# Two residual blocks: gated spatial mixing, then dilated rotary attention with gating

A Trainium2 kernel in Tile, and a series of changes to it. Each change is traced through the code, then its result is given.

Each input projection is a `Chunk` of seven Strassen-style products, and each `mm3` of a product runs three matmuls on hi and lo halves. The second block emits its chunks through `pipeline` and `drive`. `drive` counts one tick of `now` per `mm3`, four per task, and slips attention units in from `side` and merge steps in from `slow`. TensorE keeps the order of the code there because of `manual_schedule`; the other engines are ordered by Tile's dependencies and by the slots of tags such as `u`, `qk`, `mo` and `mw`. V, Q and K pass through `qk` tiles, attention results go to the DRAM tiles `od` and `sd`, and `merge` combines the three dilations. At the end `fill` and the last loop run the output matmuls from `YL` and `WO`, and the result is normalised and added to `x1d`.

## The inputs

The reference program's inputs, by name, type and shape:

~~~text
x: float32 [1, 1024, 1024]
norm_pre: float32 [2, 1024]
norm_post: float32 [2, 1024]
a_w_in: float32 [1, 1024, 6144]
a_ln_g: float32 [1, 2048]
a_ln_b: float32 [1, 2048]
a_w_s: float32 [1, 8, 128, 128]
a_b_s: float32 [1, 8, 128]
a_w_out: float32 [1, 2048, 1024]
b_w_in: float32 [1, 1024, 10240]
b_w_out: float32 [1, 1024, 1024]
~~~

## The kernel

This version passes the check below. Parts that the changes do not touch are left out, as marked.

~~~python
from collections import deque
from contextlib import ExitStack
from itertools import chain
import concourse.bass as bass
import concourse.tile as tile
from concourse import mybir
from concourse._compat import with_exitstack
from concourse.masks import make_identity
F32 = mybir.dt.float32
F32R = mybir.dt.float32r
AF = mybir.ActivationFunctionType
ALU = mybir.AluOpType
P = 128
T = 1024
D = 1024
NT = T // P
NK = D // P
GW = 2048
NG = 8
HD = 64
RATE = 0.125
WAIT = 16
SOON = 300
SLOW = 4
RATE2 = 1.0
RATE3 = 0.16
RMS_EPS = 1e-6
LN_EPS = 1e-5
@with_exitstack
def trunk_kernel(
    ctx: ExitStack,
# ... lines 32 to 49 left out
):
    nc = tc.nc
    const = ctx.enter_context(tc.tile_pool(name="const", bufs=1))
    hpool = ctx.enter_context(tc.tile_pool(name="hpool", bufs=1))
    wp = ctx.enter_context(tc.tile_pool(name="wp", bufs=1))
    dram = ctx.enter_context(tc.tile_pool(name="dram", bufs=1, space=bass.MemoryType.DRAM))
    ps = ctx.enter_context(tc.tile_pool(name="ps", bufs=1, space=bass.MemoryType.PSUM))
    ident = const.tile([P, P], F32, name="ident")
    make_identity(nc, ident)
    nhalf = const.tile([P, 8], F32, name="nhalf")
    nc.vector.memset(nhalf, -0.5)
    x1d = dram.tile([T, D], F32, name="x1d")
    vd = [dram.tile([T, 256], F32, name=f"vd{g}") for g in range(NG)]
    yad = [dram.tile([P, T], F32, name=f"yad{c}") for c in range(16)]
    ybd = [dram.tile([P, T], F32, name=f"ybd{c}") for c in range(6)]
    od = [[[dram.tile([P, T], F32, name=f"od{q}_{pr}_{g}") for g in range(3)] for pr in range(2)] for q in range(4)]
    sd = [[dram.tile([T, 12], F32, name=f"sd{q}_{pr}") for pr in range(2)] for q in range(4)]
    wd = [[dram.tile([3, 2, T], F32, name=f"wd{q}_{pr}") for pr in range(2)] for q in range(4)]
    PSB = {"mm": 3, "s": 2, "t": 2, "o": 1}
    def psum(tag, shape, name):
        return ps.tile(shape, F32, tag=tag, bufs=PSB[tag], name=name)
    def mm3(pso, l_hi, l_lo, r_hi, r_lo, start, stop, chained=False):
        nc.tensor.matmul(out=pso, lhsT=l_hi, rhs=r_hi, start=start, stop=False, skip_group_check=chained)
        nc.tensor.matmul(out=pso, lhsT=l_hi, rhs=r_lo, start=False, stop=False, skip_group_check=chained)
        nc.tensor.matmul(out=pso, lhsT=l_lo, rhs=r_hi, start=False, stop=stop, skip_group_check=chained)
    def add(out, a, b, eng=None):
        (eng or nc.vector).tensor_tensor(out=out, in0=a, in1=b, op=ALU.add)
    def sub(out, a, b, eng=None):
        (eng or nc.vector).tensor_tensor(out=out, in0=a, in1=b, op=ALU.subtract)
    def mul(out, a, b, eng=None):
        (eng or nc.vector).tensor_tensor(out=out, in0=a, in1=b, op=ALU.mult)
    def split(hi, lo, src, lo_eng=None):
        nc.scalar.copy(out=hi, in_=src)
        sub(lo, src, hi.bitcast(F32), lo_eng)
    def rstd_of(pool, sq, name, given=None):
        ms = pool.tile([P, 1], F32, tag="ms", name=f"ms_{name}", bufs=4) if pool else given[:, 0:1]
        add(ms, sq[:, 0:1], sq[:, 1:2])
        nc.vector.tensor_scalar(out=ms, in0=ms, scalar1=1.0 / D, scalar2=RMS_EPS, op0=ALU.mult, op1=ALU.add)
        r = pool.tile([P, 1], F32, tag="rstd", name=f"rstd_{name}", bufs=4) if pool else given[:, 1:2]
        nc.gpsimd.tensor_tensor(out=r, in0=ms, in1=nhalf[:, 0:1], op=ALU.pow)
        return r
    def squares(pool, sq, dh, src, name, junk=None):
        if junk is None:
            junk = pool.tile([P, 512], F32, tag="junk", bufs=1, name=f"jk_{name}_{dh}")
        nc.scalar.activation(out=junk, in_=src, func=AF.Square, accum_out=sq[:, dh:dh + 1])
    def new_ops(name, which=range(1, 8), ops=None):
        his, los = ops or ({}, {})
        for i in which:
            his[i] = hpool.tile([P, 4, 512], F32R, tag=f"ohi{i}", name=f"{name}_hi{i}")
            los[i] = hpool.tile([P, 4, 512], F32R, tag=f"olo{i}", name=f"{name}_lo{i}")
        return his, los
    flip = [0]
    def put_op(ops, i, a, t, name):
        flip[0] ^= 1
        pt = psum("s" if flip[0] else "t", [P, 4, P], f"pt_{name}_{i}")
        for j in range(4):
            nc.tensor.transpose(out=pt[:, j, :], in_=a[:, j * P:(j + 1) * P], identity=ident)
        split(ops[0][i][:, :, t * P:(t + 1) * P], ops[1][i][:, :, t * P:(t + 1) * P], pt)
    def put_top(ops, h0, t, name):
        put_op(ops, 1, h0[:, 0:512], t, name)
        put_op(ops, 2, h0[:, 512:1024], t, name)
    def put_rest(pool, ops, h0, h1, t, name, first):
        a11, a12, a21, a22 = h0[:, 0:512], h0[:, 512:1024], h1[:, 0:512], h1[:, 512:1024]
        s1 = pool.tile([P, 512], F32, tag="sums", bufs=2, name=f"sums_{name}")
        add(s1, a21, a22)
        sub(a21, a11, a21, first)
        sub(a11, s1, a11, nc.gpsimd)
        sub(a12, a12, a11, nc.gpsimd)
        for i, a in ((4, a22), (5, s1), (7, a21), (6, a11), (3, a12)):
            put_op(ops, i, a, t, name)
    HALVES = (slice(0, 512), slice(512, 1024))
    def norm_rows(pool, h, xt, gb, name):
        sq = pool.tile([P, 2], F32, tag="sqn", name=f"sqn_{name}", bufs=4)
        for dh in range(2):
            squares(pool, sq, dh, xt[:, HALVES[dh]], name)
        r = rstd_of(pool, sq, name)
        for hs_ in HALVES:
            nc.vector.scalar_tensor_tensor(out=h[:, hs_], in0=xt[:, hs_], scalar=r, in1=gb[:, hs_], op0=ALU.mult, op1=ALU.mult)
    def wtile(pool, tag, shape, dt, name):
        return pool.tile(shape, dt, tag=tag, bufs=WBUF[id(pool)][tag], name=name)
    WBUF = {id(wp): {"wraw": 5, "wt": 3, "whi": 4, "wlo": 4}}
    class Right:
        def __init__(self, pool, src, shape, name):
            self.pool, self.src, self.shape, self.name = pool, src, shape, name
            self.b, self.raws, self.ops = {}, {}, {}
        def load(self):
            for j in (0, 2, 1, 3):
                self.b[j] = wtile(self.pool, "wraw", self.shape, F32, f"wb{j}_{self.name}")
                nc.sync.dma_start(out=self.b[j], in_=self.src(j))
        def only(self, i):
            j = {1: 0, 2: 2}[i]
            self.raws = {i: wtile(self.pool, "wraw", self.shape, F32, f"we{j}_{self.name}")}
            nc.sync.dma_start(out=self.raws[i], in_=self.src(j))
            self.get(i)
        def sums(self):
            b11, b12, b21, b22 = (self.b[j] for j in range(4))
            t1, t2, t4 = (wtile(self.pool, "wt", self.shape, F32, f"wt{j}_{self.name}") for j in (1, 2, 4))
            sub(t1, b12, b11, nc.gpsimd)
            sub(t2, b22, t1, nc.gpsimd)
            sub(b12, b22, b12, nc.gpsimd)
            sub(t4, b21, t2, nc.gpsimd)
            self.raws = {1: b11, 6: t2, 2: b21, 7: b12, 5: t1, 4: t4, 3: b22}
        def get(self, i):
            hi = wtile(self.pool, "whi", self.shape, F32R, f"whi{i}_{self.name}")
            lo = wtile(self.pool, "wlo", self.shape, F32R, f"wlo{i}_{self.name}")
            split(hi, lo, self.raws[i])
            self.ops[i] = (hi, lo)
    class Chunk:
        def __init__(self, name, tags, new, rights, product, consume, out=lambda th, ct: None, done=None, hooks=None):
            self.name, self.tags, self.new, self.rights = name, tags, new, rights
            self.product, self.consume, self.out, self.done = product, consume, out, done
            self.hooks = hooks or {}
            self.J = range(len(tags) // 3)
            self.loaded, self.ready = False, set()
        def load(self):
            if not self.loaded:
                self.loaded = True
                for w in self.rights:
                    w.load()
                for w in self.rights:
                    w.sums()
        def early(self, i):
            self.ready.add(i)
            for w in self.rights:
                w.only(i)
        def prep(self, i):
            if i not in self.ready:
                self.load()
                self.ready.add(i)
                for w in self.rights:
                    w.get(i)
        def banks(self, n):
            k = len(self.J)
            return [psum(t, [P, 512], f"p{n}{j}_{self.name}") for j, t in enumerate(self.tags[n * k:n * k + k])]
        def news(self, nm):
            return [self.new(f"{nm}_{j}_{self.name}") for j in self.J]
        def each(self, f, *lists):
            for j in self.J:
                f(*(x[j] for x in lists))
        def copied(self, nm, p):
            c = self.news(nm)
            self.each(lambda o, a: nc.scalar.copy(out=o, in_=a), c, p)
            return c
        def run(self, i):
            if i == 1:
                self.pb = self.banks(0)
            elif i == 2:
                self.pa = self.banks(1)
            elif i == 5:
                self.pc = self.banks(2)
            p = self.pa if i == 2 else self.pc if i in (5, 3) else self.pb
            yield from self.product(self, i, p, i in (1, 2, 5))
            if i == 1:
                self.s1 = self.copied("s1", p)
            elif i == 2:
                c = self.out(0, 0) or self.s1
                self.each(add, c, p, self.s1)
                self.consume(0, 0, c)
            elif i == 6:
                self.x1 = self.copied("x1", p)
            elif i == 7:
                x2 = self.copied("x2", p)
                c = self.out(1, 1) or x2
                self.each(add, c, self.pc, x2)
                self.consume(1, 1, c)
            elif i == 4:
                c = self.out(1, 0)
                if c:
                    self.each(lambda o, a: nc.scalar.copy(out=o, in_=a), c, p)
                self.consume(1, 0, c or p)
            elif i == 3:
                c = self.out(0, 1) or self.x1
                self.each(add, c, p, self.x1)
                self.consume(0, 1, c)
                if self.done:
                    self.done()
            if i in self.hooks:
                self.hooks[i]()
    def in_turn(chunks, early=False, banks=5):
        out, n = [], 0
        if early:
            a, b = chunks[:2]
            out = [(a, 1), (a, 2), (b, 1), (b, 2), (a, 6), (a, 5), (a, 7), (b, 6), (a, 4)]
            out += [(a, 3), (b, 5), (b, 7)] if banks == 3 else [(b, 5), (a, 3), (b, 7)]
            n = 2
        for c, last in zip(chunks[n:], [chunks[n - 1] if n else None, *chunks[n:]]):
            if banks == 3:
                out += [(c, 1), (last, 4), (last, 3), (c, 6), (c, 2), (c, 5), (c, 7)]
            else:
                out += [(c, 1), (last, 4), (c, 2), (last, 3), (c, 6), (c, 5), (c, 7)]
        out += [(chunks[-1], 4), (chunks[-1], 3)]
        return [(c, i) for c, i in out if c]
    def pipeline(tasks, ahead, then=()):
        full = [*tasks, *then]
        at = 0
        for n, (c, i) in enumerate(tasks):
            while at < min(len(full), n + ahead + 1):
                full[at][0].prep(full[at][1])
                at += 1
            for d, _ in full[at:at + 2]:
                d.load()
            yield from c.run(i)
    def proj_t(src, ops, new, name, consume, tags=("mm",) * 3, **more):
        w = Right(wp, lambda j: src[:, j], [P, 4, P], name)
        def product(chunk, i, pp, first):
            whi, wlo = w.ops[i]
            for k in range(4):
                mm3(pp[0], whi[:, k, :], wlo[:, k, :], ops[0][i][:, k, :], ops[1][i][:, k, :], first and k == 0, k == 3, True)
                yield
        if "out" in more:
            out = more.pop("out")
            more["out"] = lambda th, ct: [out(th, ct)]
        return Chunk(name, tags, new, [w], product, lambda th, ct, a: consume(th, ct, a[0]), **more)
    def run(gen):
        for _ in gen:
            pass
    actx = ExitStack()
    stp = actx.enter_context(tc.tile_pool(name="stp", bufs=1, reuse_waits="tile"))
    stats = stp.tile([P, NT, NG, 6], F32, name="stats")
    mv = stp.tile([P, NT, 2], F32, name="mv")
    lrs = stp.tile([P, NT], F32, name="lrs")
    lms = stp.tile([P, NT], F32, name="lms")
    aops = new_ops("a", (1, 2))
    with ExitStack() as vctx:
        vp = vctx.enter_context(tc.tile_pool(name="vp", bufs=1, reuse_waits="tile"))
        WBUF[id(vp)] = {"wraw": 4, "wt": 3, "whi": 3, "wlo": 3}
        sp = vctx.enter_context(tc.tile_pool(name="sp", bufs=1, reuse_waits="tile"))
        gb = sp.tile([P, D], F32, name="gb")
        row = {}
        a11 = sp.tile([P, 4, 512], F32, name="a11")
        def stand_in(tag, name):
            return hpool.tile([P, 4, 512], F32, tag=tag, name=name)
# ... lines 282 to 284 left out
        def newv(n):
            return vp.tile([P, 512], F32, tag="vu", bufs=11, name=f"v_{n}")
        def fast(out, a, b, op):
            nc.vector.scalar_tensor_tensor(out=out, in0=a, scalar=1.0, in1=b, op0=ALU.mult, op1=op)
        def load_row(t):
            row[t] = sp.tile([P, D], F32, tag="row", bufs=4, name=f"row{t}")
            nc.sync.dma_start(out=row[t], in_=x[t * P:(t + 1) * P, :])
        def norm_row(t):
            sq = sp.tile([P, 2], F32, tag="sq", bufs=4, name=f"sqa_{t}")
            junk = squared[:, t % 2 * 2:t % 2 * 2 + 2, :].rearrange("p a b -> p (a b)")
            nc.scalar.activation(out=junk, in_=row[t], func=AF.Square, accum_out=sq[:, 0:1])
            nc.vector.tensor_scalar(out=sq[:, 0:1], in0=sq[:, 0:1], scalar1=1.0 / D, scalar2=RMS_EPS, op0=ALU.mult, op1=ALU.add)
            nc.gpsimd.tensor_tensor(out=sq[:, 1:2], in0=sq[:, 0:1], in1=nhalf[:, 0:1], op=ALU.pow)
            for hs_ in HALVES:
                nc.vector.scalar_tensor_tensor(out=row[t][:, hs_], in0=row[t][:, hs_], scalar=sq[:, 1:2], in1=gb[:, hs_], op0=ALU.mult, op1=ALU.mult)
        def turn_row(t):
            th, ts = t // 4, slice(t % 4 * P, t % 4 * P + P)
            for ch in range(2):
# ... lines 303 to 309 left out
                nc.scalar.copy(out=kept[th][ch][:, :, ts], in_=pt)
        def put(i, src, eng=None):
            new_ops("a", (i,), aops)
            for j in range(4):
                hi, lo = aops[0][i][:, j, :], aops[1][i][:, j, :]
                nc.scalar.copy(out=hi, in_=src[:, j, :])
                if eng:
                    sub(lo, src[:, j, :], hi.bitcast(F32), eng)
                else:
                    fast(lo, src[:, j, :], hi.bitcast(F32), ALU.subtract)
        def v_weights(cv):
            return [Right(pool, lambda j, kh=kh: wv[cv, kh, :, j], [P, 2, 256], f"v{cv}{kh}") for kh, pool in enumerate((wp, vp))]
        def v_chunk(cv):
            wk = v_weights(cv)
            def product(chunk, i, pp, first):
                for j in range(2):
                    for jj in range(2):
                        ts = slice((2 * j + jj) * P, (2 * j + jj + 1) * P)
                        for k in range(4):
                            whi, wlo = wk[k // 2].ops[i]
                            mm3(pp[j][:, jj * 256:jj * 256 + 256], aops[0][i][:, k, ts], aops[1][i][:, k, ts], whi[:, k % 2, :], wlo[:, k % 2, :], first and jj == k == 0, k == 3, True)
                return ()
# ... lines 332 to 366 left out
        def each(op, out, l, r):
            for j in range(4):
                fast(out[:, j, :], l[:, j, :], r[:, j, :], op)
# ... lines 370 to 391 left out
    yp = actx.enter_context(tc.tile_pool(name="yp", bufs=1, reuse_waits="tile"))
    with ExitStack() as uctx:
        ap = uctx.enter_context(tc.tile_pool(name="ap", bufs=1, reuse_waits="tile"))
        def newa(n):
            return ap.tile([P, 512], F32, tag="u", bufs=13, name=f"a_{n}")
        AT = ("mm", "t", "mm")
        def uz_chunks(g):
            us, got = {}, {}
            def fetch():
                v = ap.tile([P, NT, 256], F32, tag="v", bufs=2, name=f"v{g}")
                nc.sync.dma_start(out=v, in_=vd[g].rearrange("(b p) c -> p b c", p=P))
                lgb = ap.tile([P, 256], F32, tag="lgb", bufs=2, name=f"lgb{g}")
                lbb = ap.tile([P, 256], F32, tag="lbb", bufs=2, name=f"lbb{g}")
                nc.sync.dma_start(out=lgb, in_=lng[g].partition_broadcast(P))
                nc.sync.dma_start(out=lbb, in_=lnb[g].partition_broadcast(P))
                ws = ap.tile([P, P], F32, tag="ws", bufs=2, name=f"ws{g}")
                nc.sync.dma_start(out=ws, in_=wst[g])
                nc.gpsimd.affine_select(out=ws, in_=ws, pattern=[[1, P]], compare_op=ALU.is_ge, fill=0.0, base=0, channel_multiplier=-1)
                bb = ap.tile([P, P], F32, tag="bb", bufs=2, name=f"bb{g}")
                nc.sync.dma_start(out=bb, in_=bsp[g].partition_broadcast(P))
                got.update(v=v, lgb=lgb, lbb=lbb, ws=ws, bb=bb)
            def normalise():
                v = got["v"]
                for t in range(NT):
                    nc.vector.tensor_scalar(out=v[:, t, :], in0=v[:, t, :], scalar1=mv[:, t, 0:1], scalar2=lrs[:, t:t + 1], op0=ALU.subtract, op1=ALU.mult)
                mul(v, v, got["lgb"].unsqueeze(1).broadcast_to([P, NT, 256]))
                add(v, v, got["lbb"].unsqueeze(1).broadcast_to([P, NT, 256]))
            def u_out(th, ct, c):
                o = newa(f"u10_{g}") if (th, ct) == (1, 0) else c
                nc.scalar.activation(out=o, in_=c, func=AF.Gelu)
                us[th, ct] = o
            def z_out(th, ct, c):
                v, ws, bb = got["v"], got["ws"], got["bb"]
                sz = newa(f"z10_{g}") if (th, ct) == (1, 0) else c
                nc.scalar.activation(out=sz, in_=c, func=AF.Silu)
                psv = psum("s", [P, 4, P], f"psv_{g}_{ct}_{th}")
                for j in range(4):
                    nc.tensor.matmul(out=psv[:, j, :], lhsT=v[:, 4 * th + j, ct * P:ct * P + P], rhs=ws, start=True, stop=True)
                sv = newa(f"sv_{g}_{ct}_{th}")
                add(sv.rearrange("p (n t) -> p n t", t=P), psv, bb.unsqueeze(1).broadcast_to([P, 4, P]))
                mul(sz, sz, us[th, ct], nc.gpsimd)
                mul(sv, sv, sz)
                nc.sync.dma_start(out=yad[2 * g + ct][:, th * 512:th * 512 + 512], in_=sv)
# ... lines 435 to 439 left out
    WK = 9
    bops = new_ops("b")
    with ExitStack() as octx:
        op = octx.enter_context(tc.tile_pool(name="op", bufs=1, reuse_waits="tile"))
        gpb = op.tile([P, D], F32, name="gpb")
        nc.sync.dma_start(out=gpb, in_=gpost[0].partition_broadcast(P))
        g1b = op.tile([P, D], F32, name="g1b")
# ... lines 447 to 449 left out
        def wout_unit(tiles, dh):
            nm = f"{dh}_{tiles[0]}_{len(tiles)}"
            ds_ = slice(dh * 512, dh * 512 + 512)
            h0, h1 = tiles[0] // 4, tiles[-1] // 4 + 1
            nt = len(tiles) // (h1 - h0)
            po = {}
            for t in tiles:
                turn[0] = (turn[0] + 1) % 4
                po[t] = psum("mm" if turn[0] else "o", [P, 512], f"po_{dh}_{t}")
                if t not in yts:
                    yts[t] = op.tile([P, D], F32, tag="wk", bufs=WK, name=f"yt_{t}")
                    sq2[t] = op.tile([P, 2], F32, tag="sq2", bufs=8, name=f"sq2_{t}")
            for c in range(16):
                wr = wtile(wp, "wraw", [P, 512], F32, f"wr_{nm}_{c}")
                nc.sync.dma_start(out=wr, in_=woa[c, dh])
                oh = wtile(wp, "whi", [P, 512], F32R, f"oh_{nm}_{c}")
                ol = wtile(wp, "wlo", [P, 512], F32R, f"ol_{nm}_{c}")
                split(oh, ol, wr)
                yr = yp.tile([P, h1 - h0, nt, P], F32, tag="yr", bufs=4, name=f"yr_{nm}_{c}")
                t0 = tiles[0] % 4 * P
                nc.sync.dma_start(out=yr.rearrange("p h n t -> p h (n t)"), in_=yad[c].rearrange("p (h t) -> p h t", h=2)[:, h0:h1, t0:t0 + nt * P])
                yh = yp.tile([P, len(tiles), P], F32R, tag="yh", bufs=3, name=f"yh_{nm}_{c}")
                yl = yp.tile([P, len(tiles), P], F32R, tag="yl", bufs=3, name=f"yl_{nm}_{c}")
                split(yh, yl, yr.rearrange("p h n t -> p (h n) t"))
                for n, t in enumerate(tiles):
                    mm3(po[t], yh[:, n, :], yl[:, n, :], oh, ol, c == 0, c == 15)
            for t in tiles:
                squares(op, sq2[t], dh, po[t], f"o{t}")
                mul(yts[t][:, ds_], po[t], gpb[:, ds_])
        def post(t):
            r = rstd_of(op, sq2[t], f"pa_{t}")
            xt = op.tile([P, D], F32, tag="wk", bufs=WK, name=f"xr_{t}")
            nc.sync.dma_start(out=xt, in_=x[t * P:(t + 1) * P, :])
            for hs_ in HALVES:
                nc.vector.scalar_tensor_tensor(out=xt[:, hs_], in0=yts[t][:, hs_], scalar=r, in1=xt[:, hs_], op0=ALU.mult, op1=ALU.add)
            nc.sync.dma_start(out=x1d[t * P:(t + 1) * P, :], in_=xt)
            norm_rows(op, yts[t], xt, g1b, f"b{t}")
            hs[t] = yts[t]
            if t < 4:
                put_top(bops, hs[t], t, f"b{t}")
            else:
                put_rest(op, bops, hs[t - 4], hs[t], t - 4, f"b{t - 4}", nc.vector)
        wout_unit((0, 1, 4, 5), 0)
        wout_unit((0, 1, 4, 5), 1)
        for t in (0, 4, 1, 5):
            post(t)
        wout_unit((2, 3, 6, 7), 0)
        wout_unit((2, 3), 1)
# ... lines 498 to 504 left out
    bp = bctx.enter_context(tc.tile_pool(name="bp", bufs=1, reuse_waits="tile"))
    def toks(a, g, b0, nb):
        if g == 0:
            return a[:, b0 * P:(b0 + nb) * P]
        if g == 1:
            n = b0 % 2
            return a.rearrange("p (l r) -> p r l", r=4)[:, b0 // 2, n * P:(n + nb) * P]
        return a.rearrange("p (l r) -> p r l", r=8)[:, b0, :]
    RUNS = (1, 4, 8)
    def by_token(a, g):
        return a if g == 0 else a.rearrange("p (l r) -> p r l", r=RUNS[g])
    def by_block(a, g):
        return a if g == 0 else a.rearrange("p (r l) -> p r l", r=RUNS[g])
    def block(a, g, b, prev=0):
        if g == 0:
            return a[:, (b - prev) * P:(b + 1) * P].rearrange("p (n l) -> p n l", l=P)
        if g == 1:
            return a.rearrange("p (n r l) -> p r n l", n=2, r=4)[:, b // 2, b % 2 - prev:b % 2 + 1, :]
        return a.rearrange("p (b n l) -> p b n l", b=8, n=1)[:, b]
    def half_of(a, g, th):
        if g == 2:
            return a.rearrange("p (b n l) -> p n b l", b=8, n=2)[:, th]
        return by_block(a[:, th * 512:th * 512 + 512], g)
    cos_t = bp.tile([P, T], F32, name="cos_t")
    sin_t = bp.tile([P, T], F32, name="sin_t")
    mask = bp.tile([P, 256], F32, name="mask")
    mask2 = bp.tile([P, P], F32, name="mask2")
    nc.sync.dma_start(out=cos_t, in_=cosd)
    nc.sync.dma_start(out=sin_t, in_=sind)
    nc.sync.dma_start(out=mask, in_=maskd)
    nc.sync.dma_start(out=mask2, in_=mask2d)
    def newb(n):
        return bp.tile([P, 512], F32, tag="u", bufs=9, name=f"b_{n}")
    def qk_tile(n):
        return bp.tile([P, T], F32, tag="qk", bufs=5, name=n)
    def v_tile(n):
        return bp.tile([P, D], F32, tag="V", bufs=2, name=n)
    VS, QK, SZ, TURN = {}, {}, {}, {}
    YL = {}
    def v_chunk(q, g):
        vts = {}
        def out(th, ct):
            if ct not in vts:
                vts[ct] = qk_tile(f"vt_{q}_{g}_{ct}")
            return vts[ct][:, th * 512:th * 512 + 512]
        def turned(pr):
            V = v_tile(f"V_{q}_{g}_{pr}").rearrange("p (b h d) -> p b h d", b=8, h=2)
            for b4 in range(2):
                pt = psum("t", [P, 4, P], f"pvt_{q}_{g}_{pr}_{b4}")
                for j in range(4):
                    nc.tensor.transpose(out=pt[:, j, :], in_=toks(vts[pr], g, 4 * b4 + j, 1), identity=ident)
                nc.scalar.copy(out=V[:, 4 * b4:4 * b4 + 4].rearrange("p j h d -> p j (h d)"), in_=pt)
            VS[q, g, pr] = V
            yield
        def done():
            TURN[q, g] = turned(1)
            later(turned(0), 4)
        return proj_t(wb[q * 10 + g * 3], bops, newb, f"bv{q}{g}", lambda th, ct, o: None, out=out, done=done)
    def qk_chunk(q, g, pr):
        nm = f"{q}_{g}_{pr}"
        got = {}
        def qk_out(th, xy, a):
            ts = slice(th * 512, th * 512 + 512)
            c = newb(f"c{xy}{th}_{nm}")
            mul(by_block(c, g), by_token(a, g), by_token(cos_t[:, ts], g))
            s_ = newb(f"s10_{nm}") if (th, xy) == (1, 0) else a
            mul(s_, a, sin_t[:, ts])
            got[th, xy] = (c, s_)
            if (th, 1 - xy) not in got:
                return
            if not QK.get((q, g, pr)):
                QK[q, g, pr] = (qk_tile(f"Q_{nm}"), qk_tile(f"K_{nm}"))
            Qt, Kt = QK[q, g, pr]
            xc, xs = got[th, 0]
            yc, ys = got[th, 1]
            sub(by_block(xc, g), by_block(xc, g), by_token(ys, g))
            add(by_block(yc, g), by_block(yc, g), by_token(xs, g))
            for i, (dst, o) in enumerate(((Qt, 0), (Qt, 64), (Kt, 0), (Kt, 64))):
                nc.sync.dma_start(out=half_of(dst[o:o + 32, :], g, th), in_=by_block(xc[32 * i:32 * i + 32, :], g))
                nc.sync.dma_start(out=half_of(dst[o + 32:o + 64, :], g, th), in_=by_block(yc[32 * i:32 * i + 32, :], g))
        def done():
            later(lambda: attention(q, g, pr), WAIT)
            if (q, g, pr) == (3, 2, 1):
                rate[0] = RATE3
        return proj_t(wb[q * 10 + g * 3 + 1 + pr], bops, newb, f"bqk{nm}", qk_out, done=done)
    def z_chunk(q):
        def z_out(th, ct, c):
            o = newb(f"z10_{q}") if (th, ct) == (1, 0) else c
            nc.scalar.activation(out=o, in_=c, func=AF.Silu)
            if q == 3:
                SZ[q, th, ct] = o
                return
            while (q, ct, th) not in merged:
                step_slow()
            y, kept = newb(f"y_{q}_{ct}_{th}"), ybd[2 * q + ct][:, HALVES[th]]
            nc.sync.dma_start(out=y, in_=kept)
            mul(o, o, y, nc.gpsimd)
            nc.sync.dma_start(out=kept, in_=o)
        return proj_t(wb[q * 10 + 9], bops, newb, f"bz{q}", z_out, hooks={2: lambda: prep(0), 7: lambda: prep(1)} if q == 3 else None)
    merged, through = set(), set()
    slow = deque()
    class Unit:
        def __init__(self, att, u):
            self.q, self.g, self.pr, self.st = att
            self.n = 4 if self.g == 2 else 2
            self.b, self.last = self.n * u, self.n * u + self.n == 8
            self.nm = f"{self.q}_{self.g}_{self.pr}_{u}"
            self.lone = self.g == 2
            if self.lone:
                self.use = [[j] for j in range(4)]
            else:
                self.use = [[2 * j + kk for kk in range(0 if self.prev(self.b + j) else 1, 2)] for j in range(2)]
            self.first = self.use[0][0]
        def prev(self, b):
            return (self.g == 0 and b > 0) or (self.g == 1 and b % 2 == 1)
        def scores(self):
            Qt, Kt = QK[self.q, self.g, self.pr]
# ... lines 622 to 629 left out
            self.S = [bp.tile([P, 512], F32, tag="St", bufs=2, name=f"St_{self.nm}_{hh}") for hh in range(2)]
# ... lines 631 to 653 left out
        def transp(self):
            self.PT = bp.tile([P, 2, 4, P], F32, tag="PT", bufs=2, name=f"PT_{self.nm}")
# ... lines 656 to 662 left out
        def values(self):
# ... lines 664 to 676 left out
            oT = bp.tile([P, 512], F32, tag="oT", bufs=1, name=f"oT_{self.nm}")[:, 0:w]
# ... lines 678 to 684 left out
    def attention(q, g, pr):
        st = bp.tile([P, 8, 2, 2], F32, tag="st", bufs=2, name=f"st_{q}_{g}_{pr}")
        units = [Unit((q, g, pr, st), u) for u in range(2 if g == 2 else 4)]
        return units[:2] + [TURN.pop((q, g))] + units[2:] if pr == 0 else units
    going = [None, None]
    def attend(unit):
        if going[0]:
            going[0].transp()
        if going[1]:
            going[1].values()
        if unit:
            unit.scores()
        going[:] = [unit, going[0]]
    def merge(q, pr, last=False):
        c, nm = 2 * q + pr, f"{q}_{pr}"
        if last:
            os_ = [qk_tile(f"mo_{nm}_{g}") for g in range(3 - pr)] + [v_tile(f"mo_{nm}_2")] * pr
            for g in range(3):
                nc.sync.dma_start(out=os_[g], in_=od[q][pr][g])
            yield
        mg = bp.tile([P, 8, 12], F32, tag="mg", bufs=1, name=f"mg_{nm}")
        nc.sync.dma_start(out=mg, in_=sd[q][pr].rearrange("(b i) w -> i b w", i=P))
        yield
        yield
        mv_ = mg.rearrange("p b (g h s) -> p b g h s", g=3, h=2)
        nmx, sm = mv_[:, :, :, :, 0], mv_[:, :, :, :, 1]
        e = bp.tile([P, 3, 2, 8], F32, tag="e", bufs=1, name=f"e_{nm}")
        eg = [e[:, g].rearrange("p h b -> p b h") for g in range(3)]
        nc.vector.tensor_tensor(out=eg[1], in0=nmx[:, :, 0], in1=nmx[:, :, 1], op=ALU.min)
        nc.vector.tensor_tensor(out=eg[0], in0=eg[1], in1=nmx[:, :, 2], op=ALU.min)
        for g in (2, 1, 0):
            sub(eg[g], eg[0], nmx[:, :, g])
        nc.scalar.activation(out=e, in_=e, func=AF.Exp)
        for g in range(3):
# ... lines 719 to 721 left out
        add(total, total, sm[:, :, 2])
        nc.vector.reciprocal(out=total, in_=total)
        for g in range(3):
            mul(eg[g], eg[g], total)
        yield
        if not last:
            yield
            yield
            yield
        wt_ = psum("t", [P, P], f"wT_{nm}")
        nc.tensor.transpose(out=wt_[0:48, :], in_=e.rearrange("p g h b -> p (g h b)"), identity=ident)
        wT = bp.tile([P, 512], F32, tag="oT", bufs=1, name=f"wTs_{nm}")[0:48, 0:P]
        nc.scalar.copy(out=wT, in_=wt_[0:48, :])
        nc.sync.dma_start(out=wd[q][pr].rearrange("g h (b i) -> (g h b) i", i=P), in_=wT)
        yield
        def load(th, g):
            o = bp.tile([P, 512], F32, tag="mo", bufs=2, name=f"mo_{nm}_{th}_{g}")
            w = bp.tile([P, 512], F32, tag="mw", bufs=2, name=f"mw_{nm}_{th}_{g}")
            src = od[q][pr][g]
            if g == 0:
                nc.sync.dma_start(out=o, in_=src[:, HALVES[th]])
            elif g == 1:
                nc.sync.dma_start(out=o.rearrange("p (r i) -> p r i", r=4), in_=src.rearrange("p (r n i) -> n p r i", r=4, n=2)[th])
            else:
                nc.sync.dma_start(out=o.rearrange("p (b i) -> p b i", b=8), in_=src.rearrange("p (b n i) -> n p b i", b=8, n=2)[th])
            for h in range(2):
                nc.sync.dma_start(out=w[64 * h:64 * h + 64, :], in_=wd[q][pr][g, h, HALVES[th]].partition_broadcast(64))
            return o, w
        def weighted(g, ow):
            o, w = ow
            wv_ = w.rearrange("p (i r) -> p i r", r=RUNS[g])
            mul(wv_, o.rearrange("p (r i) -> p i r", r=RUNS[g]), wv_)
            return w
        if last:
            def whole(tag):
                return bp.tile([P, D], F32, tag=tag, bufs=2, name=f"mw_{tag}_{nm}")
            wide = [whole("V"), None, cos_t] if pr == 0 else [sin_t, whole("PT"), whole("PT")]
            ws_ = [[w[:, hs_] for hs_ in HALVES] if w is not None else
                   [bp.tile([P, 512], F32, tag="mo", bufs=2, name=f"mwh_{nm}_{th}") for th in range(2)] for w in wide]
            def spread(g, h, cols, tile_, hs_):
                nc.sync.dma_start(out=tile_[64 * h:64 * h + 64, cols], in_=wd[q][pr][g, h, hs_].partition_broadcast(64))
# ... lines 763 to 770 left out
            for th in range(2):
# ... lines 772 to 780 left out
                mul(sz, ows[0], sz)
                split(YL[c][:, 0, HALVES[th]], YL[c][:, 1, HALVES[th]], sz)
                yield
            return
        for th in range(2):
            ow0, ow1 = load(th, 0), load(th, 1)
            yield
            acc = ow0[0]
            mul(acc, acc, ow0[1])
            ow2 = load(th, 2)
            add(acc, acc, weighted(1, ow1))
            yield
            add(acc, acc, weighted(2, ow2))
            nc.sync.dma_start(out=ybd[c][:, HALVES[th]], in_=acc)
            merged.add((q, pr, th))
            yield
    side = deque()
    credit, rate = [0.5], [RATE]
    now = [0]
    def later(work, wait=0):
        side.append((now[0] + wait, work))
    def step_side(force=False):
        while side:
            at, work = side[0]
            if at > now[0] and not force:
                return False
            if isinstance(work, Unit):
                side.popleft()
                attend(work)
                return True
            if callable(work):
                side.popleft()
                side.extendleft((at, w) for w in reversed(work()))
                continue
            try:
                next(work)
                return True
            except StopIteration:
                side.popleft()
        if (force or rate[0] != RATE) and any(going):
            attend(None)
            return True
        return False
    def step_slow():
        while slow:
            try:
                next(slow[0])
                return
            except StopIteration:
                slow.popleft()
    def drive(gen):
        for _ in gen:
            now[0] += 1
            if now[0] % SLOW == 0:
                step_slow()
            credit[0] = min(credit[0] + rate[0], 2.0)
            if credit[0] >= 1.0:
                credit[0] -= 1.0
                step_side()
    htags = [f"o{w}{i}" for i in (6, 2, 5, 7, 4, 3) for w in ("hi", "lo")]
    WO = []
    def wo_tile(c, his, los):
        WO.append((his, los))
        for dh in range(2):
            wr = wtile(wp, "wraw", [P, 512], F32, f"bwr_{c}_{dh}")
            nc.sync.dma_start(out=wr, in_=wob[c, dh])
            split(his[dh], los[dh], wr)
    def prep(c):
        YL[c] = hpool.tile([P, 2, T], F32R, tag=htags[2 * c], name=f"yl{c}")
        w = hpool.tile([P, 2, D], F32R, tag=htags[2 * c + 1], name=f"wo{c}")
        wo_tile(c, *([w[:, i, hs_] for hs_ in HALVES] for i in range(2)))
        for th in range(2):
            yr = wtile(wp, "wt", [P, 512], F32, f"byr_{c}_{th}")
            nc.sync.dma_start(out=yr, in_=ybd[c][:, HALVES[th]])
            split(YL[c][:, 0, HALVES[th]], YL[c][:, 1, HALVES[th]], yr, nc.gpsimd)
    chunks = []
    for q in range(4):
        for g in range(3):
            chunks += [v_chunk(q, g), qk_chunk(q, g, 0), qk_chunk(q, g, 1)]
            if 0 < q < 3 and g == 1:
                chunks.append(z_chunk(q - 1))
    chunks += [z_chunk(2), z_chunk(3)]
    tasks = in_turn(chunks, True, 3)
    run(pipeline(tasks[:4], 3, tasks[4:]))
    with tc.manual_schedule(engines={mybir.EngineType.PE}):
        drive(pipeline(tasks[4:], 3))
    for c in (6, 7):
        YL[c] = hpool.tile([P, 2, T], F32R, tag=("ohi1", "olo1")[c - 6], name=f"yl{c}")
    while slow:
        step_slow()
    part = [(t, dh) for t in range(NT) for dh in range(2)]
    PO = {}
    def out_mm(t, dh, cs, tag):
        if (t, dh) not in PO:
            PO[t, dh] = psum(tag, [P, 512], f"bpo_{t}_{dh}")
        tsl = slice(t * P, (t + 1) * P)
        for c in cs:
            mm3(PO[t, dh], YL[c][:, 0, tsl], YL[c][:, 1, tsl], WO[c][0][dh], WO[c][1][dh], c == 0, c == 7)
    def fill():
        for c in range(6):
            if c < 4:
                prep(c + 2)
            for n in range(3):
                out_mm(*part[n], [c], "mm")
                yield
        while step_side(True):
            pass
        for c in (6, 7):
            wo_tile(c, *([wtile(wp, t_, [P, 512], F32R, f"{t_}o{c}{dh}") for dh in range(2)] for t_ in ("whi", "wlo")))
        for n, tag in ((3, "s"), (4, "s"), (5, "o"), (6, "t"), (7, "t")):
            for c in range(6):
                out_mm(*part[n], [c], tag)
                yield
    def ending():
        m = merge(3, 0, True)
        while step_side(True):
            if (3, 2, 0) in through:
                next(m, None)
            yield
        yield from m
        yield from merge(3, 1, True)
    rest = ending()
    for n, _ in enumerate(fill()):
        if (n + 1) * RATE2 // 1 > n * RATE2 // 1:
            next(rest, None)
    run(rest)
    gqb = [bp.tile([P, 2, 256], F32, tag="St", bufs=2, name=f"gqb{dh}").rearrange("p a b -> p (a b)") for dh in range(2)]
    for dh in range(2):
        nc.sync.dma_start(out=gqb[dh], in_=gpost[1, HALVES[dh]].partition_broadcast(P))
    small = bp.tile([P, NT, 4], F32, tag="mg", bufs=1, name="small")
    for t in range(NT):
        tsl = slice(t * P, (t + 1) * P)
        xt = qk_tile(f"bxr_{t}")
        nc.sync.dma_start(out=xt, in_=x1d[tsl, :])
        yt = [newb(f"byt_{t}_{dh}") for dh in range(2)]
        sq = small[:, t, 0:2]
        for dh in range(2):
            out_mm(t, dh, range(6 if (t, dh) in PO else 0, 8), "mm")
            squares(bp, sq, dh, PO[t, dh], f"bo{t}", bp.tile([P, 512], F32, tag="mo", bufs=2, name=f"jk_{t}_{dh}"))
            mul(yt[dh], PO[t, dh], gqb[dh])
        r = rstd_of(None, sq, f"pb_{t}", small[:, t, 2:4])
        for dh, hs_ in enumerate(HALVES):
            nc.vector.scalar_tensor_tensor(out=xt[:, hs_], in0=yt[dh], scalar=r, in1=xt[:, hs_], op0=ALU.mult, op1=ALU.add)
            nc.sync.dma_start(out=out[tsl, hs_], in_=xt[:, hs_])
    bctx.close()
def _consts(np):
    inv = (1.0 / (np.float32(10000.0) ** (np.arange(0, HD, 2, dtype=np.float32) / np.float32(HD)))).astype(np.float32)
    ang = (np.arange(T, dtype=np.float32)[:, None] * inv[None, :]).astype(np.float32)
    cos = np.ascontiguousarray(np.tile(np.cos(ang).astype(np.float32).T, (4, 1)))
    sin = np.ascontiguousarray(np.tile(np.sin(ang).astype(np.float32).T, (4, 1)))
    neg = np.float32(-1.0e30)
    i = np.arange(P)[:, None]
    j = np.arange(2 * P)[None, :]
    rel = P + i - j
    mask = np.where((rel >= 0) & (rel <= P), np.float32(0.0), neg).astype(np.float32)
# ... lines 936 to 938 left out
def kernel(x, norm_pre, norm_post, a_w_in, a_ln_g, a_ln_b, a_w_s, a_b_s, a_w_out, b_w_in, b_w_out):
# ... lines 940 to 944 left out
    def blocks(w, n):
        return w.reshape(2, 4, P, 2, n).transpose(2, 0, 3, 1, 4).reshape(P, 4, 4, n)
# ... lines 947 to 988 left out
    for name, a in ins:
        arrays[f"in_{name}_dram"] = a
        args.append(nc.dram_tensor(f"in_{name}_dram", a.shape, mybir.dt.from_np(a.dtype), kind="ExternalInput").ap())
    args.append(nc.dram_tensor("out_0_dram", (T, D), F32, kind="ExternalOutput").ap())
# ... lines 993 to 997 left out
~~~

## The check

Each version is built for the chip and then run in the instruction-level simulator with its race detector on. The run must end, and the outputs must be finite and agree with the reference within bounds. A version can fail by a data race (a PSUM bank conflict among them), a semaphore race, a deadlock, NaN or inf, wrong values, a read of memory that it has not written, or a refusal by the build. The simulator fills memory that was never written with NaN and refuses most reads of bytes that still belong to an earlier tile. Tile gives a tile its slot at its first write; tiles of one tag take their slots in the order in which the code first writes them, while other ready work may be reordered; a deadlock over slots is found when the kernel is built.

## Change 1, to the kernel above

~~~diff
--- before.py
+++ after.py
@@ -534,9 +534,9 @@
     nc.sync.dma_start(out=mask, in_=maskd)
     nc.sync.dma_start(out=mask2, in_=mask2d)
     def newb(n):
-        return bp.tile([P, 512], F32, tag="u", bufs=9, name=f"b_{n}")
+        return bp.tile([P, 512], F32, tag="u", bufs=8, name=f"b_{n}")
     def qk_tile(n):
-        return bp.tile([P, T], F32, tag="qk", bufs=5, name=n)
+        return bp.tile([P, T], F32, tag="qk", bufs=6, name=n)
     def v_tile(n):
         return bp.tile([P, D], F32, tag="V", bufs=2, name=n)
     VS, QK, SZ, TURN = {}, {}, {}, {}
@@ -736,7 +736,7 @@
         yield
         def load(th, g):
             o = bp.tile([P, 512], F32, tag="mo", bufs=2, name=f"mo_{nm}_{th}_{g}")
-            w = bp.tile([P, 512], F32, tag="mw", bufs=2, name=f"mw_{nm}_{th}_{g}")
+            w = bp.tile([P, 512], F32, tag="mw", bufs=1, name=f"mw_{nm}_{th}_{g}")
             src = od[q][pr][g]
             if g == 0:
                 nc.sync.dma_start(out=o, in_=src[:, HALVES[th]])
~~~

The change gives tag `u` eight slots instead of nine, tag `qk` six instead of five, and tag `mw` one instead of two. Two things are to be checked: whether eight `u` slots cover every `newb` tile that `qk_chunk` and `z_chunk` keep live before a release can come, and whether the read of `ow0[1]` in `merge` can finish without anything that waits for the next `mw` tile.

In a `qk_chunk` the tasks run 1, 6, 2, 5, 7, 4, 3 (the first one has 2 before 6), with task 1 of the next chunk before task 4. Through task 7 they write `s1`, `x1`, `c00`, `x2` and `c11`. The next `s1` makes six, and task 4 adds `c01` and `s10`: eight tiles. The `sub` and `add` for `th` 1 then read `x2` and `s10` for the last time, on VectorE and without a `qk` tile, so the ninth tile, `c10`, gets a slot. A `z_chunk` frees each `y` after one `mul`, and for `q` 3 it keeps four tiles and allocates no `y`. The `c` tiles of the chunk before leave with its transfers into Q and K. When a chunk first writes Q and K, at most four older `qk` tiles have a reader still to be emitted, so two of the six slots come free without a later matmul. At 2, 4 and 2 KiB per slot the pool's size is unchanged.

`load(th, 0)` fills `o` and `w`; `mul(acc, acc, ow0[1])` needs just those two tiles. The `w` of `load(th, 1)` waits for that `mul`. The third `w` waits for `add(acc, acc, weighted(1, ow1))`, which reads only tiles already loaded. No read waits for a later `mw` tile.

Verdict: it passes the check.

Result: the version passed the check.

## Change 2, to the kernel above

~~~diff
--- before.py
+++ after.py
@@ -18,8 +18,8 @@
 GW = 2048
 NG = 8
 HD = 64
-RATE = 0.125
-WAIT = 16
+RATE = 0.13
+WAIT = 14
 SOON = 300
 SLOW = 4
 RATE2 = 1.0
@@ -817,7 +817,7 @@
                 return True
             except StopIteration:
                 side.popleft()
-        if (force or rate[0] != RATE) and any(going):
+        if force and any(going):
             attend(None)
             return True
         return False
~~~

The change raises `RATE` to 0.13, lowers `WAIT` to 14, and lets `step_side` flush `going` only when forced. Two things are to be checked: whether attention work still precedes, in TensorE order, the projection matmuls that need the `qk` slots it frees, and whether the units left in `going` get their `transp` and `values` before `merge(3, 1, True)` reads `od` and `sd`.

Let D be the tick at which a `qk_chunk` with `pr` 0 runs `done`. Its attention is five side steps: two units, `turned(1)`, two units; with `g` 2 it is three. The last `scores` frees Q and K. The next v chunk's second `vt` tile takes such a slot in the `add` of task 7, which reads `self.pc`. Task 3 accumulates into that bank, and its matmuls start at tick D+53 at the earliest: 16 ticks, a block of 28, then 8. Attention opens at D+14. At 0.13 a step follows within 7 ticks and four more within 31, so the fifth is out by D+52. `turned(1)`, the third step, is out by D+37 and frees the slot that the first `vt` takes, before the task 1 at D+45 that wants the bank this `vt` evacuates. Of the next five steps the units of `pr` 1 end by D+83, before the next `c10` takes the ninth `u` slot at D+84, so no projection matmul waits for their Q and K slots. All five end by D+91, before the next opening at D+98, so no backlog builds.

After its last unit `attend` leaves two units in `going`. `ending` repeats `step_side(True)` until it returns False; with `side` empty, `attend(None)` runs one `transp` and one `values`, then the other `values`. `merge(3, 1, True)` is created after that loop, so its reads of `od` and `sd` follow both.

Verdict: it passes the check.

Result: the version passed the check.

## Change 3, to the kernel above

~~~diff
--- before.py
+++ after.py
@@ -19,7 +19,7 @@
 NG = 8
 HD = 64
 RATE = 0.125
-WAIT = 16
+WAIT = 14
 SOON = 300
 SLOW = 4
 RATE2 = 1.0
@@ -795,7 +795,7 @@
             merged.add((q, pr, th))
             yield
     side = deque()
-    credit, rate = [0.5], [RATE]
+    credit, rate = [0.25], [RATE]
     now = [0]
     def later(work, wait=0):
         side.append((now[0] + wait, work))
~~~

The change lowers `WAIT` from 16 to 14 and starts `credit` at 0.25 instead of 0.5. Two things are to be checked: whether the shifted attention units release `qk` slots before, in TensorE order, any projection matmul that depends on those slots, and whether the loop in `z_out` always finds the merges it needs in `slow` or `merged`.

With `credit` 0.25 and rate 0.125, side steps fall at ticks 6, 14, 22 and so on. A `qk_chunk` at index k runs `done` at D = 28k+16, so `WAIT` opens its attention at the even tick D+14 and the first step comes at most 6 ticks later. With `pr` 0 the work is at most five steps, 8 ticks apart, so the last `scores` is out by D+52. The slot it frees goes to the next v chunk's second `vt`, written by an `add` that reads `self.pc`; task 3, which accumulates into that bank, starts at D+53 at the earliest. `turned(1)`, the third step, is out by D+36 and frees the slot that the first `vt` takes, before the task 1 at D+45 that wants the bank this `vt` evacuates. The units of `pr` 1 end by D+84, and until then nine `u` slots hold all tiles up to the next `c10`, so no projection matmul waits for their Q and K slots. Five further steps in all end by D+92, before the next opening at D+98.

The last units of queries 0, 1 and 2 get `values` from the second `attend` of the following query: ticks 318, 598 and 878, against 324, 604 and 884 in the kernel above. `z_out` first tests `merged` at 416, 696 and 1060, as there, and its loop calls `step_slow()` itself if a merge is missing. Its merges therefore become available no later than in the passing kernel.

Verdict: it passes the check.

Result: the version passed the check.

## Change 4, on top of change 2

~~~diff
--- before.py
+++ after.py
@@ -18,7 +18,7 @@
 GW = 2048
 NG = 8
 HD = 64
-RATE = 0.13
+RATE = 0.125
 WAIT = 14
 SOON = 300
 SLOW = 4
@@ -795,7 +795,7 @@
             merged.add((q, pr, th))
             yield
     side = deque()
-    credit, rate = [0.5], [RATE]
+    credit, rate = [0.75], [RATE]
     now = [0]
     def later(work, wait=0):
         side.append((now[0] + wait, work))
~~~

The change returns `RATE` to 0.125 and starts `credit` at 0.75, keeping `WAIT` at 14 and the forced-only flush of `going`. Two things are to be checked: whether every merge that `z_out` waits for in `merged` has entered `slow` by then, and whether each `qk` slot's last TensorE reader precedes the projection matmuls that wait, through `newb` tiles and banks, for that slot.

With `credit` 0.75 and rate 0.125, side steps fall at ticks 2, 10, 18 and so on. The `values` call for the last unit of query q comes from the second `attend` of query q+1: ticks 322, 602 and 882 for q 0, 1 and 2. The kernel at the top has them at 324, 604 and 884. `z_out` first tests `merged` at 416, 696 and 1060 in both, and its loop steps `slow` itself if a merge is missing, so each merge is available no later than it is there.

Let D be the even tick of `done` for `pr` 0. Attention opens at D+14, first steps by D+20, and its fifth step is out by D+52. That `scores` frees the slot of the next second `vt`, whose `add` reads `self.pc`; task 3 on that bank starts at D+53 at the earliest. `turned(1)`, the third step, is out by D+36 and frees the slot of the next first `vt`, whose bank is wanted at D+45. The four units of `pr` 1 end by D+84. The next Q and K transfers are emitted at D+80, and nine `u` slots hold the nine tiles `s1` to `c10`, so the projection matmuls between do not wait for them.

Verdict: it passes the check.

Result: the version passed the check.

## Change 5, on top of change 1

~~~diff
--- before.py
+++ after.py
@@ -127,7 +127,7 @@
             nc.vector.scalar_tensor_tensor(out=h[:, hs_], in0=xt[:, hs_], scalar=r, in1=gb[:, hs_], op0=ALU.mult, op1=ALU.mult)
     def wtile(pool, tag, shape, dt, name):
         return pool.tile(shape, dt, tag=tag, bufs=WBUF[id(pool)][tag], name=name)
-    WBUF = {id(wp): {"wraw": 5, "wt": 3, "whi": 4, "wlo": 4}}
+    WBUF = {id(wp): {"wraw": 5, "wt": 3, "whi": 4, "wlo": 3}}
     class Right:
         def __init__(self, pool, src, shape, name):
             self.pool, self.src, self.shape, self.name = pool, src, shape, name
@@ -534,7 +534,7 @@
     nc.sync.dma_start(out=mask, in_=maskd)
     nc.sync.dma_start(out=mask2, in_=mask2d)
     def newb(n):
-        return bp.tile([P, 512], F32, tag="u", bufs=8, name=f"b_{n}")
+        return bp.tile([P, 512], F32, tag="u", bufs=9, name=f"b_{n}")
     def qk_tile(n):
         return bp.tile([P, T], F32, tag="qk", bufs=6, name=n)
     def v_tile(n):
@@ -600,7 +600,7 @@
             nc.sync.dma_start(out=y, in_=kept)
             mul(o, o, y, nc.gpsimd)
             nc.sync.dma_start(out=kept, in_=o)
-        return proj_t(wb[q * 10 + 9], bops, newb, f"bz{q}", z_out, hooks={2: lambda: prep(0), 7: lambda: prep(1)} if q == 3 else None)
+        return proj_t(wb[q * 10 + 9], bops, newb, f"bz{q}", z_out, hooks={i: lambda c=c: prep(c) for c, i in enumerate((2, 5, 7, 4))} if q == 3 else None)
     merged, through = set(), set()
     slow = deque()
     class Unit:
@@ -705,7 +705,8 @@
         mg = bp.tile([P, 8, 12], F32, tag="mg", bufs=1, name=f"mg_{nm}")
         nc.sync.dma_start(out=mg, in_=sd[q][pr].rearrange("(b i) w -> i b w", i=P))
         yield
-        yield
+        if not last:
+            yield
         mv_ = mg.rearrange("p b (g h s) -> p b g h s", g=3, h=2)
         nmx, sm = mv_[:, :, :, :, 0], mv_[:, :, :, :, 1]
         e = bp.tile([P, 3, 2, 8], F32, tag="e", bufs=1, name=f"e_{nm}")
~~~

The change cuts `wlo` to three slots, restores nine `u` slots, calls `prep` for 0 to 3 from hooks of `z_chunk(3)`, and drops one `yield` from the last merges. Two things are to be checked: whether `WO[c]` holds the weights of `c` given every `prep` call, including those in `fill`, and whether three `wlo` slots hold all the tiles that `out_mm` needs for `c` 6 and 7.

The hooks call `prep` for 0, 1, 2 and 3, and `fill` still calls `prep(c + 2)` for `c` 0 to 3, so 2 and 3 are prepared twice. `wo_tile` appends, so `WO` holds 0, 1, 2, 3, 2, 3, 4, 5, 6, 7: `WO[4]` is the second tile of 2. Both tiles named `wo2` have tag `htags[5]`, `olo5`, with one slot in `hpool`.

The first is `WO[2]`, and `out_mm` reads it for every `t` up to 7, so it is released only at `t` 7 of the last loop. The second waits for it. `part[0]` to `part[2]` hold the three `mm` banks and need `WO[4]` for `c` 4. From `t` 4 on the last loop needs an `mm` bank, which those parts keep. So the last read of `WO[2]` waits for a bank, the bank for `WO[4]`, and `WO[4]` for `WO[2]`. `olo7` closes the same way.

The weights of 6 and 7 land in `WO[8]` and `WO[9]`, which `out_mm` never indexes. Their `wlo` tiles have no reader and leave at once, so three slots do not block there.

Verdict: it deadlocks.

Result: the version deadlocked.

~~~text
DeadlockException: Deadlock detected!
Tile wo2_17922 (needed by I-17925, InstTensorCopy from kernel.py::82) is waiting for a slot of tag 'olo5' of pool 'hpool' (bufs=1); all of that tag's slots are held by wo2_17855.
Tile wo3_17977 (needed by I-17980, InstTensorCopy from kernel.py::82) is waiting for a slot of tag 'olo7' of pool 'hpool' (bufs=1); all of that tag's slots are held by wo3_17887.
Tile bpo_4_0_18404 (needed by I-18405, InstMatmult from kernel.py::72) is waiting for a slot of tag 'mm' of pool 'ps' (bufs=3); all of that tag's slots are held by bpo_0_0_17939, bpo_0_1_17950, bpo_1_0_17956.
Tile bxr_6_18534 (needed by I-18535, InstDMACopy from kernel.py::915) is waiting for a slot of tag 'qk' of pool 'bp' (bufs=6); all of that tag's slots are held by bxr_0_18284, bxr_1_18313, bxr_2_18342, bxr_3_18371, bxr_4_18400, bxr_5_18467.
[cut]
~~~

## Change 6, to the kernel above

This one passes the check and is taken as given; a later change starts from it.

~~~diff
--- before.py
+++ after.py
@@ -22,7 +22,6 @@
 WAIT = 16
 SOON = 300
 SLOW = 4
-RATE2 = 1.0
 RATE3 = 0.16
 RMS_EPS = 1e-6
 LN_EPS = 1e-5
@@ -600,7 +599,7 @@
             nc.sync.dma_start(out=y, in_=kept)
             mul(o, o, y, nc.gpsimd)
             nc.sync.dma_start(out=kept, in_=o)
-        return proj_t(wb[q * 10 + 9], bops, newb, f"bz{q}", z_out, hooks={2: lambda: prep(0), 7: lambda: prep(1)} if q == 3 else None)
+        return proj_t(wb[q * 10 + 9], bops, newb, f"bz{q}", z_out, hooks={i: lambda c=c: prep(c) for c, i in enumerate((2, 5, 7, 4))} if q == 3 else None)
     merged, through = set(), set()
     slow = deque()
     class Unit:
@@ -705,7 +704,8 @@
         mg = bp.tile([P, 8, 12], F32, tag="mg", bufs=1, name=f"mg_{nm}")
         nc.sync.dma_start(out=mg, in_=sd[q][pr].rearrange("(b i) w -> i b w", i=P))
         yield
-        yield
+        if not last:
+            yield
         mv_ = mg.rearrange("p b (g h s) -> p b g h s", g=3, h=2)
         nmx, sm = mv_[:, :, :, :, 0], mv_[:, :, :, :, 1]
         e = bp.tile([P, 3, 2, 8], F32, tag="e", bufs=1, name=f"e_{nm}")
@@ -852,7 +852,7 @@
         for th in range(2):
             yr = wtile(wp, "wt", [P, 512], F32, f"byr_{c}_{th}")
             nc.sync.dma_start(out=yr, in_=ybd[c][:, HALVES[th]])
-            split(YL[c][:, 0, HALVES[th]], YL[c][:, 1, HALVES[th]], yr, nc.gpsimd)
+            split(YL[c][:, 0, HALVES[th]], YL[c][:, 1, HALVES[th]], yr)
     chunks = []
     for q in range(4):
         for g in range(3):
@@ -878,8 +878,8 @@
             mm3(PO[t, dh], YL[c][:, 0, tsl], YL[c][:, 1, tsl], WO[c][0][dh], WO[c][1][dh], c == 0, c == 7)
     def fill():
         for c in range(6):
-            if c < 4:
-                prep(c + 2)
+            if c < 2:
+                prep(c + 4)
             for n in range(3):
                 out_mm(*part[n], [c], "mm")
                 yield
@@ -892,18 +892,20 @@
                 out_mm(*part[n], [c], tag)
                 yield
     def ending():
-        m = merge(3, 0, True)
         while step_side(True):
-            if (3, 2, 0) in through:
-                next(m, None)
-            yield
-        yield from m
-        yield from merge(3, 1, True)
+            yield
+        ms = [merge(3, pr, True) for pr in range(2)]
+        for pr, wait in ((0, 1), (0, 3), (0, 9), (0, 1), (1, 1), (1, 1), (0, 1), (1, 6), (1, 1), (1, 1), (0, 2), (0, 2), (1, 2), (1, 2)):
+            next(ms[pr])
+            for _ in range(wait):
+                yield
     rest = ending()
-    for n, _ in enumerate(fill()):
-        if (n + 1) * RATE2 // 1 > n * RATE2 // 1:
+    with tc.manual_schedule(engines={mybir.EngineType.PE}):
+        for _ in fill():
             next(rest, None)
-    run(rest)
+        run(rest)
+        for n in range(8):
+            out_mm(*part[n], [6], "mm")
     gqb = [bp.tile([P, 2, 256], F32, tag="St", bufs=2, name=f"gqb{dh}").rearrange("p a b -> p (a b)") for dh in range(2)]
     for dh in range(2):
         nc.sync.dma_start(out=gqb[dh], in_=gpost[1, HALVES[dh]].partition_broadcast(P))
@@ -915,7 +917,7 @@
         yt = [newb(f"byt_{t}_{dh}") for dh in range(2)]
         sq = small[:, t, 0:2]
         for dh in range(2):
-            out_mm(t, dh, range(6 if (t, dh) in PO else 0, 8), "mm")
+            out_mm(t, dh, range(7 if (t, dh) in PO else 0, 8), "mm")
             squares(bp, sq, dh, PO[t, dh], f"bo{t}", bp.tile([P, 512], F32, tag="mo", bufs=2, name=f"jk_{t}_{dh}"))
             mul(yt[dh], PO[t, dh], gqb[dh])
         r = rstd_of(None, sq, f"pb_{t}", small[:, t, 2:4])
~~~

## Change 7, on top of change 6

~~~diff
--- before.py
+++ after.py
@@ -22,6 +22,7 @@
 WAIT = 16
 SOON = 300
 SLOW = 4
+RATE2 = 1.0
 RATE3 = 0.16
 RMS_EPS = 1e-6
 LN_EPS = 1e-5
@@ -126,7 +127,7 @@
             nc.vector.scalar_tensor_tensor(out=h[:, hs_], in0=xt[:, hs_], scalar=r, in1=gb[:, hs_], op0=ALU.mult, op1=ALU.mult)
     def wtile(pool, tag, shape, dt, name):
         return pool.tile(shape, dt, tag=tag, bufs=WBUF[id(pool)][tag], name=name)
-    WBUF = {id(wp): {"wraw": 5, "wt": 3, "whi": 4, "wlo": 4}}
+    WBUF = {id(wp): {"wraw": 5, "wt": 3, "whi": 4, "wlo": 3}}
     class Right:
         def __init__(self, pool, src, shape, name):
             self.pool, self.src, self.shape, self.name = pool, src, shape, name
@@ -535,7 +536,7 @@
     def newb(n):
         return bp.tile([P, 512], F32, tag="u", bufs=9, name=f"b_{n}")
     def qk_tile(n):
-        return bp.tile([P, T], F32, tag="qk", bufs=5, name=n)
+        return bp.tile([P, T], F32, tag="qk", bufs=6, name=n)
     def v_tile(n):
         return bp.tile([P, D], F32, tag="V", bufs=2, name=n)
     VS, QK, SZ, TURN = {}, {}, {}, {}
@@ -599,7 +600,7 @@
             nc.sync.dma_start(out=y, in_=kept)
             mul(o, o, y, nc.gpsimd)
             nc.sync.dma_start(out=kept, in_=o)
-        return proj_t(wb[q * 10 + 9], bops, newb, f"bz{q}", z_out, hooks={i: lambda c=c: prep(c) for c, i in enumerate((2, 5, 7, 4))} if q == 3 else None)
+        return proj_t(wb[q * 10 + 9], bops, newb, f"bz{q}", z_out, hooks={2: lambda: prep(0), 7: lambda: prep(1)} if q == 3 else None)
     merged, through = set(), set()
     slow = deque()
     class Unit:
@@ -704,8 +705,7 @@
         mg = bp.tile([P, 8, 12], F32, tag="mg", bufs=1, name=f"mg_{nm}")
         nc.sync.dma_start(out=mg, in_=sd[q][pr].rearrange("(b i) w -> i b w", i=P))
         yield
-        if not last:
-            yield
+        yield
         mv_ = mg.rearrange("p b (g h s) -> p b g h s", g=3, h=2)
         nmx, sm = mv_[:, :, :, :, 0], mv_[:, :, :, :, 1]
         e = bp.tile([P, 3, 2, 8], F32, tag="e", bufs=1, name=f"e_{nm}")
@@ -736,7 +736,7 @@
         yield
         def load(th, g):
             o = bp.tile([P, 512], F32, tag="mo", bufs=2, name=f"mo_{nm}_{th}_{g}")
-            w = bp.tile([P, 512], F32, tag="mw", bufs=2, name=f"mw_{nm}_{th}_{g}")
+            w = bp.tile([P, 512], F32, tag="mw", bufs=1, name=f"mw_{nm}_{th}_{g}")
             src = od[q][pr][g]
             if g == 0:
                 nc.sync.dma_start(out=o, in_=src[:, HALVES[th]])
@@ -852,7 +852,7 @@
         for th in range(2):
             yr = wtile(wp, "wt", [P, 512], F32, f"byr_{c}_{th}")
             nc.sync.dma_start(out=yr, in_=ybd[c][:, HALVES[th]])
-            split(YL[c][:, 0, HALVES[th]], YL[c][:, 1, HALVES[th]], yr)
+            split(YL[c][:, 0, HALVES[th]], YL[c][:, 1, HALVES[th]], yr, nc.gpsimd)
     chunks = []
     for q in range(4):
         for g in range(3):
@@ -878,8 +878,8 @@
             mm3(PO[t, dh], YL[c][:, 0, tsl], YL[c][:, 1, tsl], WO[c][0][dh], WO[c][1][dh], c == 0, c == 7)
     def fill():
         for c in range(6):
-            if c < 2:
-                prep(c + 4)
+            if c < 4:
+                prep(c + 2)
             for n in range(3):
                 out_mm(*part[n], [c], "mm")
                 yield
~~~

The change restores the earlier `prep` placement, GpSimd subtraction and second `yield` in `merge`, and sets `wlo` to three slots, `qk` to six and `mw` to one. Two things are to be checked: whether three `wlo` slots hold all the tiles that `wo_tile` fills for `c` 6 and 7, and whether seven `next` calls in `ending` carry each `merge(3, pr, True)` through its last write of `YL`.

`wo_tile` for `c` 6 and 7 writes four `wlo` tiles in order: 6 with `dh` 0 and 1, then 7 with `dh` 0 and 1. `prep` runs once per `c`, so these are `WO[6]` and `WO[7]`, and `out_mm` reads each for all eight `t`. Three slots take the first three; the fourth waits for a release. The first three are last read at `t` 7.

`part[0]`, `part[1]` and `part[2]` hold the three `mm` banks. `part[0]` finishes with `dh` 0 weights, and `t` 4, `dh` 0 takes its bank. `part[1]`, which is `t` 0, `dh` 1, needs the fourth tile for `c` 7. Everything later in the loop evacuates into `mo` and `u` tiles that come after those of `part[1]` in their tags, so `part[2]` and `t` 4, `dh` 0 keep their banks too. `t` 4, `dh` 1 finds none, `t` 7 is never reached, and no `wlo` slot is released.

The number of `next` calls decides how much of `YL` a run finds written. The slot circle is found earlier, when the kernel is built.

Verdict: it deadlocks.

Result: the version deadlocked.

~~~text
DeadlockException: Deadlock detected!
Tile wloo71_18069 (needed by I-18077, InstTensorTensor from kernel.py::78) is waiting for a slot of tag 'wlo' of pool 'wp' (bufs=3); all of that tag's slots are held by wloo60_18056, wloo61_18057, wloo70_18068.
Tile bxr_6_18485 (needed by I-18486, InstDMACopy from kernel.py::916) is waiting for a slot of tag 'qk' of pool 'bp' (bufs=6); all of that tag's slots are held by bxr_0_18259, bxr_1_18282, bxr_2_18305, bxr_3_18328, bxr_4_18351, bxr_5_18418.
Tile bpo_4_1_18383 (needed by I-18384, InstMatmult from kernel.py::72) is waiting for a slot of tag 'mm' of pool 'ps' (bufs=3); all of that tag's slots are held by bpo_0_1_17916, bpo_1_0_17922, bpo_4_0_18355.
If the tiles on a line above must be live at the same time, raise bufs= for their tag or give some of them another tag.
[cut]
~~~

## Change 8, on top of change 3

~~~diff
--- before.py
+++ after.py
@@ -18,7 +18,7 @@
 GW = 2048
 NG = 8
 HD = 64
-RATE = 0.125
+RATE = 0.13
 WAIT = 14
 SOON = 300
 SLOW = 4
@@ -795,7 +795,7 @@
             merged.add((q, pr, th))
             yield
     side = deque()
-    credit, rate = [0.25], [RATE]
+    credit, rate = [0.75], [RATE]
     now = [0]
     def later(work, wait=0):
         side.append((now[0] + wait, work))
~~~

The change raises `RATE` to 0.13 and starts `credit` at 0.75, leaving `WAIT` at 14. Two things are to be checked: whether each `qk` slot is released by attention work that precedes, in TensorE order, the projection matmuls that depend on that slot, and whether `V` tiles written by `turned` wait only for `values` calls already emitted at the new pace.

Let D be the tick at which a `qk_chunk` with `pr` 0 runs `done`. `WAIT` opens its attention at D+14. At 0.13, whatever the starting `credit`, a side step follows within 7 ticks and four more within 31, so the five steps (two units, `turned(1)`, two units) are out by D+52. The last `scores` frees the slot that the next v chunk's second `vt` takes. That `add` reads `self.pc`, and task 3 accumulates into the bank from D+53. `turned(1)`, the third step, is out by D+37; it frees the slot that the first `vt` takes before the next chunk's task 1, at D+45, wants the bank that this `vt` evacuates. The units of `pr` 1 end by D+83, before the next `c10` takes the ninth `u` slot at D+84, so no projection matmul waits for their Q and K slots. Five further steps in all end by D+91, before the next opening at D+98.

Tag `V` has two slots. `side` is first in, first out, so `turned(0)` stands behind at least two units of the earlier `pr` 1, whose `attend` calls emit the last `values` of `pr` 0. `turned(1)` stands behind `units[:2]`, which emit the last `values` of `pr` 1. The deque fixes this order at any pace.

Verdict: it passes the check.

Result: the version passed the check.
